# A change to a kernel

A Trainium2 kernel in Tile. Each change is traced through the code before it is run; then its result is given, and at the end why.

## The inputs

From the reference program:

~~~python
D_MODEL = 1024
BATCH = 1
SEQ = 1024
DEPTH = 2
N_EVEN = (DEPTH + 1) // 2
N_ODD = DEPTH // 2
ALPHA = (2 * DEPTH) ** 0.25
BETA = (8 * DEPTH) ** -0.25
LN_EPS = 1e-5
SC_WIDTH = D_MODEL
SC_KERNEL = 3
SSM_INNER = D_MODEL
SSM_HEADDIM = 64
SSM_HEADS = SSM_INNER // SSM_HEADDIM
SSM_GROUPS = 2
SSM_STATE = 128
SSM_CONV = 4
SSM_CHUNK = 128
SSM_XBC = SSM_INNER + 2 * SSM_GROUPS * SSM_STATE
MIX0_IN = 3 * SC_WIDTH + SSM_INNER + SSM_XBC + SSM_HEADS
MIX0_OUT = SC_WIDTH + SSM_INNER
FOX_HEADS = 16
FOX_HEADDIM = D_MODEL // FOX_HEADS
FOX_WIDTH = FOX_HEADS * FOX_HEADDIM
FOX_IN = 3 * FOX_WIDTH + FOX_HEADS
FOX_BLOCK = 128
D_FF = 2816
FFN_KERNEL = 3
kernel_name = 'hybrid_sconv_ssd_fox_deepnorm'
~~~

The reference program's inputs, by name, type and shape:

~~~text
x: float32 [1, 1024, 1024]
sc_ssm_w_in: float32 [1, 1024, 5648]
sc_conv_w: float32 [1, 3, 1024]
ssm_conv_w: float32 [1, 4, 1536]
ssm_conv_b: float32 [1, 1536]
ssm_dt_bias: float32 [1, 16]
ssm_a_log: float32 [1, 16]
ssm_d: float32 [1, 16]
ssm_norm_g: float32 [1, 1024]
sc_ssm_w_out: float32 [1, 2048, 1024]
fox_w_in: float32 [1, 1024, 3088]
fox_b_f: float32 [1, 16]
fox_w_out: float32 [1, 1024, 1024]
ffn_w_up: float32 [2, 1024, 5632]
ffn_conv_w: float32 [2, 3, 5632]
ffn_conv_b: float32 [2, 5632]
ffn_w_down: float32 [2, 2816, 1024]
ln_mix_g: float32 [2, 1024]
ln_mix_b: float32 [2, 1024]
ln_ffn_g: float32 [2, 1024]
ln_ffn_b: float32 [2, 1024]
~~~

## The kernel

This version passes the check below. Parts that the changes do not touch are left out, as marked.

~~~python
import math
from contextlib import ExitStack
from itertools import chain
import concourse.bass as bass
import concourse.tile as tile
from concourse import mybir
from concourse._compat import with_exitstack
from concourse.masks import make_identity
F32 = mybir.dt.float32
F32R = mybir.dt.float32r
BF16 = mybir.dt.bfloat16
AF = mybir.ActivationFunctionType
ALU = mybir.AluOpType
PSUM = bass.MemoryType.PSUM
DRAM = bass.MemoryType.DRAM
P = 128
L = 1024
D = 1024
NT = L // P
KD = D // P
NH = 16
DFF = 2816
NFF = DFF // P
ALPHA = 4.0 ** 0.25
EPS = 1e-5
MASKED = 1e38
LAG, VLAG = 2, 4
XLAG = 2
LEAD = 12
FILL, FILL7 = 36, 72
class Ring:
    def __init__(self, places):
        self.places, self.n = list(places), -1
    def __call__(self):
        self.n += 1
        return self.places[self.n % len(self.places)]
class Net:
    def __init__(self, ctx, tc, io):
        self.ctx, self.tc, self.nc, self.io = ctx, tc, tc.nc, io
        pool = lambda name, **k: ctx.enter_context(tc.tile_pool(name=name, **k))
        self.const = pool("const", bufs=1)
        self.xp = pool("xT", bufs=1)
        self.wp = pool("w", bufs=1)
        self.ps = pool("ps", bufs=1, space=PSUM)
        self.mm_next, self.after, self.late = 0, [], []
        self.low_engine = self.nc.vector
        self.dr = pool("dr", bufs=1, space=DRAM)
        self.small = pool("small", bufs=4)
        self.consts()
    def mm_ps(self):
        n, self.mm_next = self.mm_next, (self.mm_next + 1) % 3
        return self.ps.tile([P, L], F32, tag=f"mm{n}", name="mm")
    def sm_ps(self):
        return self.ps.tile([P, 512], F32, tag="sm", name="sm", bufs=2)
    def consts(self):
        nc, c, io = self.nc, self.const, self.io
        self.ident = c.tile([P, P], F32, name="ident")
        make_identity(nc, self.ident)
        self.tri = c.tile([P, P], F32, name="tri")
        nc.gpsimd.memset(self.tri, 1.0)
        nc.gpsimd.affine_select(out=self.tri, in_=self.tri, compare_op=ALU.is_ge, fill=0.0,
                                base=0, pattern=[[1, P]], channel_multiplier=-1)
        self.ones = c.tile([P, P], F32, name="ones")
        nc.gpsimd.memset(self.ones, 1.0)
        self.nhalf = c.tile([P, 16], F32, name="nhalf")
        nc.gpsimd.memset(self.nhalf, -0.5)
    def params(self):
        nc, c, io = self.nc, self.const, self.io
        def load(name, shape, src):
            t = c.tile(shape, F32, name=name)
            nc.sync.dma_start(t, src)
            return t
        self.ffn_cw = load("ffn_cw", [P, 2, 44, 3], io["ffn_conv_w"])
        self.ffn_cb = load("ffn_cb", [P, 2, 44], io["ffn_conv_b"])
        self.sc_cw = load("sc_cw", [P, 8, 3], io["sc_conv_w"])
        self.ssm_cw = load("ssm_cw", [P, 12, 4], io["ssm_conv_w"])
# ... lines 77 to 82 left out
        self.b_f = load("b_f", [P, NH], row(io["fox_b_f"]))
    def split(self, high, low, src, engine=None):
        self.nc.scalar.copy(high, src)
        (engine or self.nc.vector).tensor_sub(low, src, high.bitcast(F32))
    def raw(self, src):
        t = self.wp.tile([P, D], F32, tag="wraw", name="wraw", bufs=2)
        self.nc.sync.dma_start(t, src)
        return t
    def weight(self, src, into=None):
        h, l = into or [self.wp.tile([P, D], F32R, tag=t, name=t, bufs=2) for t in ("wh", "wl")]
        self.split(h, l, self.raw(src), self.low_engine)
        return h, l
    def pair(self, pool, tag, bufs):
        return [pool.tile([P, D], F32R, tag=tag + x, name=tag + x, bufs=bufs) for x in "hl"]
    def new_xT(self):
        self.xh = self.xp.tile([P, KD, L], F32R, tag="xh", name="xh")
        self.xl = self.xp.tile([P, KD, L], F32R, tag="xl", name="xl")
        self.fresh = 2
    def project(self, *srcs):
        nc = self.nc
        ws = [src if isinstance(src, (tuple, list)) else self.weight(src) for src in srcs]
        ps = [self.mm_ps() for _ in srcs]
        steps = [(half, k, t, n) for k in range(KD) for t in range(len(srcs)) for n in range(3) for half in range(2)]
        if self.fresh > 0:
            self.fresh -= len(srcs)
            steps.sort(key=lambda s: s[0])
        for half, k, t, n in steps:
            if half:
                while self.after:
                    self.after.pop(0)()
            h, l = ws[t]
            w, x = ((h, self.xh), (h, self.xl), (l, self.xh))[n]
            hs = slice(half * 512, half * 512 + 512)
            nc.tensor.matmul(ps[t][:, hs], lhsT=w[:, k * P:(k + 1) * P], rhs=x[:, k, hs],
                             start=(k == 0 and n == 0), stop=(k == KD - 1 and n == 2))
        return ps if len(srcs) > 1 else ps[0]
    def conv(self, out, ps, w, bias=None):
        nc = self.nc
        K = w.shape[-1]
        if bias is None:
            nc.scalar.activation(out, ps, AF.Copy, scale=w[:, K - 1:K])
        else:
            nc.scalar.activation(out, ps, AF.Identity, scale=w[:, K - 1:K], bias=bias)
        for s in range(1, K):
            nc.vector.scalar_tensor_tensor(out=out[:, s:], in0=ps[:, :L - s], scalar=w[:, K - 1 - s:K - s],
                                           in1=out[:, s:], op0=ALU.mult, op1=ALU.add)
    def big(self, pool, n, name, dtype=F32):
        return pool.tile([P, 2, L], dtype, tag=f"{pool.name}{n}", name=name)
    def two(self, *a):
        t = self.big(*a)
        return [t[:, 0, :], t[:, 1, :]]
    def new_combinations(self):
        flat = [self.xp.tile([P, KD, L], F32R, tag=t, name=t).rearrange("p k l -> p (k l)") for t in ("xh", "xl")]
        at = [f[:, n * 2048:(n + 1) * 2048] for f in flat for n in range(4)]
        at += [self.big(self.xe, n, "xc", F32R).rearrange("p k l -> p (k l)") for n in range(6)]
        at = [a.rearrange("p (k l) -> p k l", k=4) for a in at]
        self.xc = [(at[2 * m], at[2 * m + 1]) for m in range(7)]
    def to_xc(self, m, i, half):
        ps = self.sm_ps()
        for k in range(4):
            self.nc.tensor.transpose(ps[:, k * P:(k + 1) * P], half[:, k * P:(k + 1) * P], self.ident)
        ts = slice(i % 4 * P, i % 4 * P + P)
        h, l = self.xc[m]
        self.split(h[:, :, ts], l[:, :, ts], ps.rearrange("p (k t) -> p k t", k=4))
    def combine(self, i, r):
        V = self.nc.vector
        a, b = r[i], r[i + 4]
        lo, hi = slice(0, 512), slice(512, D)
        self.to_xc(2, i, b[:, hi])
        V.tensor_sub(a[:, lo], b[:, lo], a[:, lo])
        self.to_xc(3, i, a[:, lo])
        V.tensor_sub(b[:, lo], b[:, hi], b[:, lo])
        V.tensor_sub(a[:, hi], a[:, hi], b[:, hi])
        V.tensor_sub(b[:, hi], b[:, hi], a[:, lo])
        self.to_xc(4, i, b[:, hi])
        V.tensor_add(a[:, hi], a[:, hi], a[:, lo])
        self.late += [(5, i, b[:, lo]), (6, i, a[:, hi])]
    def late_combinations(self):
        while self.late:
            self.to_xc(*self.late.pop(0))
    def pair_a(self, a, ops):
        h, l = ops(), ops()
        self.split(h, l, a)
        return {n: (h[:, s], l[:, s]) for n, s in (("a11", slice(0, 512)), ("a12", slice(512, D)))}
    def pair_b(self, w, a, b, ops, sums):
        G = self.nc.gpsimd
        lo, hi = slice(0, 512), slice(512, D)
        s12, s34 = sums(), sums()
        G.tensor_tensor(s12[:, lo], b[:, lo], b[:, hi], op=ALU.add)
        G.tensor_tensor(s12[:, hi], s12[:, lo], a[:, lo], op=ALU.subtract)
        G.tensor_tensor(s34[:, lo], a[:, lo], b[:, lo], op=ALU.subtract)
        G.tensor_tensor(s34[:, hi], a[:, hi], s12[:, hi], op=ALU.subtract)
        def split(names, s):
            h, l = ops(), ops()
            self.split(h, l, s)
            w.update((n, (h[:, c], l[:, c])) for n, c in zip(names, (lo, hi)))
        split(("s1", "s2"), s12)
        bb = ops()
        self.split(bb[:, lo], bb[:, hi], b[:, hi])
        w["a22"] = bb[:, lo], bb[:, hi]
        yield
        split(("s3", "s4"), s34)
    def multiply(self, bank, w, m, more=False):
        x = self.xc[m]
        steps = [(k, n) for k in range(4) for n in range(3)]
        for k, n in steps:
            a, b = ((0, 0), (0, 1), (1, 0))[n]
            self.nc.tensor.matmul(bank, lhsT=w[a][:, k * P:(k + 1) * P], rhs=x[b][:, k, :],
                                  start=not more and (k, n) == steps[0], stop=(k, n) == steps[-1],
                                  skip_group_check=True)
    def pair_begin(self, w, c):
        xy = self.mm_ps()
        x, y = xy[:, :512], xy[:, 512:]
        self.multiply(x, w["a11"], 0)
        self.multiply(y, w["a12"], 1)
        self.nc.scalar.copy(c[:, 0, :], x)
        self.nc.vector.tensor_add(c[:, 0, :], c[:, 0, :], y)
        return x
    def pair_end(self, w, c, x, sixth_late):
# ... lines 202 to 204 left out
        def p5():
            self.multiply(z, w["s1"], 3)
            nc.scalar.copy(c[:, 3, :], z)
        def p7():
            self.multiply(v, w["s3"], 5)
            V.tensor_add(c[:, 3, :], c[:, 3, :], v)
        def p6():
            self.multiply(x, w["s2"], 4, more=True)
            nc.scalar.copy(c[:, 1:3, :], x.unsqueeze(1).broadcast_to([P, 2, 512]))
            V.tensor_add(c[:, 3, :], c[:, 3, :], x)
        def p3():
            self.multiply(z, w["s4"], 2, more=True)
# ... lines 217 to 219 left out
        V.tensor_add(c[:, 1:3, :], c[:, 1:3, :], zv.rearrange("p (a b) -> p a b", a=2))
    def down(self, ys, ws, evac, late=0, order=range(NT), lag=XLAG):
        nc = self.nc
        n = len(ys)
        blocks = [order[:3]] + [[i] for i in order[3:]] if late else [[i] for i in order]
        after = self.after
        for block in blocks:
            ps = {i: self.mm_ps() for i in block}
            for js in (range(n - late), range(n - late, n)):
                for i in block:
                    for j in js:
                        (yh, yl), (wh, wl) = ys[j], ws[j]
                        for m, (y, w) in enumerate(((yh, wh), (yh, wl), (yl, wh))):
                            for hs in (slice(0, 512), slice(512, D)):
                                nc.tensor.matmul(ps[i][:, hs], lhsT=y[:, i * P:(i + 1) * P], rhs=w[:, hs],
                                                 start=(j == 0 and m == 0), stop=(j == n - 1 and m == 2))
            while len(after) > lag - 1:
                after.pop(0)()
            after += [then for then in [evac(i, ps[i]) for i in block] if then]
# ... lines 239 to 252 left out
    def inv_sqrt(self, out, var, n):
        v = self.small.tile([P, n], F32, tag="isq", name="isq")
        self.nc.vector.tensor_scalar_add(v, var, EPS)
        self.nc.gpsimd.tensor_tensor(out, v, self.nhalf[:, :n], op=ALU.pow)
    def thin_weight(self, src, into):
        nc = self.nc
        raw = self.wp.tile([P, KD, P], F32, tag="wraw", name="wraw", bufs=2)
        nc.gpsimd.memset(raw, 0.0)
        nc.sync.dma_start(raw[:, :, :NH], src)
        self.split(*into, raw.rearrange("p k c -> p (k c)"))
        return into
    def token_major_16(self, ps, t):
        nc = self.nc
        nc.scalar.copy(t[:NH], ps[:NH])
        tp = self.sm_ps()
        for i in range(NT):
            nc.tensor.transpose(tp[:, i * NH:(i + 1) * NH], t[:NH, i * P:(i + 1) * P], self.ident[:NH, :NH])
        return tp
    def ln_params(self, pool, g, b, tag=None):
        t = [pool.tile([P, D], F32, name=n, **(dict(tag=tag, bufs=2) if tag else {})) for n in ("lng", "lnb")]
        for x, src in zip(t, (g, b)):
            self.nc.sync.dma_start(x, src.broadcast_to([P, D]))
        return t
    def layer_norm(self, r, ps, rsum, lg, lb, spare=None):
        nc, V = self.nc, self.nc.vector
        t = lambda name: self.small.tile([P, 1], F32, tag=name, name=name)
        nm, sq, rs = t("nm"), t("sq"), t("rs")
        V.tensor_scalar_mul(nm, rsum, -1.0 / D)
        squares, y = (ps, r) if spare is None else (spare, ps)
        nc.scalar.activation(squares, r, AF.Square, bias=nm, accum_out=sq)
        V.scalar_tensor_tensor(out=y, in0=r, scalar=nm, in1=lg, op0=ALU.add, op1=ALU.mult)
        V.tensor_scalar(sq, sq, 1.0 / D, EPS, op0=ALU.mult, op1=ALU.add)
        nc.gpsimd.tensor_tensor(rs, sq, self.nhalf[:, :1], op=ALU.pow)
        V.scalar_tensor_tensor(out=r, in0=y, scalar=rs, in1=lb, op0=ALU.mult, op1=ALU.add)
    def to_xT(self, i, r):
        nc = self.nc
        ts = slice(i * P, (i + 1) * P)
        for q in range(2):
            ps = self.sm_ps()
            for k in range(4):
                nc.tensor.transpose(ps[:, k * P:(k + 1) * P], r[:, (4 * q + k) * P:(4 * q + k + 1) * P], self.ident)
            ks = slice(4 * q, 4 * q + 4)
            self.split(self.xh[:, ks, ts], self.xl[:, ks, ts], ps.rearrange("p (k t) -> p k t", k=4))
    def ffn(self, layer, r, last):
        nc, tc, io = self.nc, self.tc, self.io
        xh, xl = self.xh, self.xl
        with tc.tile_pool(name=f"ffn{layer}", bufs=1) as fp:
            lg, lb = self.ln_params(fp, io["ln_ffn_g"][layer], io["ln_ffn_b"][layer])
            rsum = self.small.tile([P, NT], F32, tag="rsum", name="rsum", bufs=1)
            def up(j):
                t, begun = [], []
                if j == 0:
                    begun = self.project(*[io["ffn_w_up"][layer, c] for c in (j, NFF + j)])
                for c in (j, NFF + j):
                    ps = begun.pop(0) if begun else self.project(io["ffn_w_up"][layer, c])
                    a = fp.tile([P, L], F32, tag="ug", name="ug", bufs=4)
                    self.conv(a, ps, self.ffn_cw[:, layer, c], self.ffn_cb[:, layer, c:c + 1])
                    t.append(a)
                u, g = t
                nc.scalar.activation(g, g, AF.Silu)
                nc.vector.tensor_mul(u, u, g)
                h, l = self.pair(fp, "y", 4)
                self.split(h, l, u)
                return h, l
            spare = fp.tile([P, D], BF16, name="spare")
            ys = []
            groups = [range(g, g + 2) for g in range(0, NFF - 4, 2)] + [range(NFF - 4, NFF)]
            for group in groups:
                first, final = group[0] == 0, group[-1] == NFF - 1
                while len(ys) < min(group[-1] + 2, NFF):
                    ys.append(up(len(ys)))
                ws = []
                for n, j in enumerate(group):
                    into = self.pair(fp, "w", 3) if n < 3 else \
                        [fp.tile([P, D], F32R, tag="ug", name="w" + x, bufs=4) for x in "hl"]
                    ws.append(self.weight(io["ffn_w_down"][layer, j], into))
                if final and not last:
                    self.new_xT()
                def evac(i, ps):
                    nc.vector.scalar_tensor_tensor(out=r[i], in0=r[i], scalar=ALPHA if first else 1.0, in1=ps,
                                                   op0=ALU.mult, op1=ALU.add,
                                                   **({"accum_out": rsum[:, i:i + 1]} if final else {}))
                    if final:
                        self.layer_norm(r[i], ps, rsum[:, i:i + 1], lg, lb, spare if i > 4 else None)
                        if last:
                            nc.sync.dma_start(io["out"][i * P:(i + 1) * P, :], r[i])
                        else:
                            return lambda: self.to_xT(i, r[i])
                self.down([ys[j] for j in group], ws, evac, late=1 if final else 0)
    def ffn_pairs(self, layer):
        nc, tc, io = self.nc, self.tc, self.io
        V = nc.vector
        y_d = self.dr.tile([NFF, P, L], F32, name="y_d")
        ops = Ring(self.two(self.eb, 3, "wo", F32R))
        second = Ring([self.wp.tile([P, L], F32R, tag="wl", name="wo", bufs=2) for _ in range(2)])
        sums = Ring(self.two(self.eb, 2, "ws"))
        cs = Ring([self.big(self.eb, n, "c").rearrange("p k l -> p (k l)").rearrange("p (a b) -> p a b", a=4)
                   for n in range(2)])
        wide = {t: [self.wp.tile([P, L], F32, tag=t, name=n, bufs=2) for n in ns]
                for t, ns in (("wraw", ("wr", "wr")), ("wh", ("wr", "ug")), ("wl", ("ug", "ug")))}
        raws = Ring(wide["wraw"] + wide["wh"][:1])
        ug = Ring(wide["wh"][1:] + wide["wl"])
        def raw(c, t=None):
            t = raws() if t is None else t
            nc.sync.dma_start(t, io["ffn_w_up"][layer, c])
            return t
        def gate(j, c):
            flat = c.rearrange("p a b -> p (a b)")
            u, g = ug(), ug()
            for a, n, s in ((u, j, slice(0, L)), (g, NFF + j, slice(L, 2 * L))):
                self.conv(a, flat[:, s], self.ffn_cw[:, layer, n], self.ffn_cb[:, layer, n:n + 1])
            nc.scalar.activation(g, g, AF.Silu)
            V.tensor_mul(u, u, g)
            nc.sync.dma_start(y_d[j], u)
        a = [raw(0), raw(1)]
        w = [self.pair_a(t, o) for t, o in zip(a, (ops, second))]
        c = [cs(), cs()]
        third, last_of_half, fourth = self.after
        last_of_half()
        x = [self.pair_begin(w[0], c[0])]
        third()
        self.late_combinations()
        fourth()
        self.after.clear()
        self.late_combinations()
        ops.places += [self.rp.tile([P, L], F32R, tag=f"r{i}", name="wo") for i in (0, 4, 1, 5, 2, 6, 3, 7)]
        for _ in self.pair_b(w[0], a[0], raw(NFF), ops, sums):
            pass
        x.append(self.pair_begin(w[1], c[1]))
        then = self.pair_b(w[1], a[1], raw(NFF + 1), ops, sums)
        next(then)
        for j in range(NFF):
            if 2 <= j + 1 < NFF:
                a, b = raw(j + 1), raw(NFF + j + 1)
                w.append(self.pair_a(a, ops))
                then = self.pair_b(w[j + 1], a, b, ops, sums)
                next(then)
            self.pair_end(w[j], c[j], x[j], j == 0)
            next(then, None)
            if 2 <= j + 1 < NFF:
                c.append(cs())
                x.append(self.pair_begin(w[j + 1], c[j + 1]))
            gate(j, c[j])
        *staged, last = [self.wp.tile([P, D], F32, tag=t, name="raw", bufs=2) for t in ("wraw", "wraw", "wh", "wh")]
        staged = Ring(staged)
        rsum = self.small.tile([P, NT], F32, tag="rsum", name="rsum", bufs=1)
        spare = self.spare
        of = lambda pool, n: self.two(pool, n, "yw", F32R)
        fours = lambda a: [a[n:n + 4] for n in range(0, len(a), 4)]
        side = lambda: fours([t for n in range(6) for t in of(self.xe, n)] + of(self.eb, 0) + of(self.eb, 1))
        corner = lambda: [of(self.eb, 2) + of(self.eb, 3)]
        def centre(*tags):
            t = [self.xp.tile([P, KD, L], F32R, tag=t, name="yw" + t) for t in tags]
            return fours([a[:, k, :] for a in t for k in range(KD)])
        groups = [lambda: centre("xh", "xl"), side, lambda: centre("xh") + corner(), side,
                  lambda: centre("xl") + corner(), side]
        done = 0
        for n, places in enumerate(groups):
            begins, final = n == 0, n == len(groups) - 1
            ys, ws = [], []
            for place in places():
                for into, src in ((ys, y_d[done]), (ws, io["ffn_w_down"][layer, done])):
                    raw = staged()
                    nc.sync.dma_start(raw, src)
                    h, l = place[2 * (into is ws):][:2]
                    self.split(h, l, raw)
                    into.append((h, l))
                done += 1
            if begins:
                staged.places.append(last)
                r = [self.rp.tile([P, D], F32, tag=f"r{i}", name=f"r{i}") for i in range(NT)]
                for i in range(NT):
                    nc.sync.dma_start(r[i], self.x_d[i * P:(i + 1) * P, :])
            if final:
                lg, lb = self.two(self.eb, 2, "ln")
                nc.sync.dma_start(lg, io["ln_ffn_g"][layer].broadcast_to([P, D]))
                nc.sync.dma_start(lb, io["ln_ffn_b"][layer].broadcast_to([P, D]))
                self.new_xT()
            def evac(i, ps):
                V.scalar_tensor_tensor(out=r[i], in0=r[i], scalar=ALPHA if begins else 1.0, in1=ps,
                                       op0=ALU.mult, op1=ALU.add,
                                       **({"accum_out": rsum[:, i:i + 1]} if final else {}))
                if final:
                    self.layer_norm(r[i], ps, rsum[:, i:i + 1], lg, lb, spare if i > 4 else None)
                    return lambda: self.to_xT(i, r[i])
            self.down(ys, ws, evac, late=2 if begins else 1 if final else 0)
        assert done == NFF
        return r
    def mixer0(self):
        nc, tc, io = self.nc, self.tc, self.io
        V = nc.vector
        win = io["sc_ssm_w_in"]
        self.new_xT()
        self.fresh = 0
        first = []
        for k in range(KD):
            if k < 2:
                first.append(self.weight(win[32 + k]))
            raw = self.rp.tile([P, L], F32, tag=f"r{k}", name="xraw")
            nc.sync.dma_start(raw, io["xT"][k])
            self.split(self.xh[:, k, :], self.xl[:, k, :], raw)
        ya_d = self.dr.tile([8, P, L], F32, name="ya_d")
        acs_d = self.dr.tile([P, P], F32, name="acs_d")
        u_d = self.dr.tile([8, P, L], F32, name="u_d")
        self.x_d = self.dr.tile([L, D], F32, name="x_d")
        halves = lambda t: [t[:, :512], t[:, 512:]]
        cv = Ring(self.two(self.eb, 0, "cv"))
        if True:
            xs = [self.rp.tile([P, D], F32, tag=f"r{c}", name=f"xs{c}") for c in range(NT)]
            if True:
                rest = self.two(self.xe, 1, "Rx")
                rx, xdts = rest[:1], Ring(halves(rest[1]))
                bcs = self.two(self.xe, 2, "bc") + self.two(self.xe, 3, "bc")
                btoks = self.two(self.xe, 4, "btok")
                rest = self.two(self.xe, 5, "xy")
                xdds, yos = Ring(halves(rest[0])), Ring(halves(rest[1]))
                rest = self.two(self.eb, 2, "S")
# ... lines 470 to 486 left out
                ea = self.small.tile([P, NH], F32, tag="ea", name="ea", bufs=1)
# ... lines 488 to 533 left out
                def ssd(c, g):
# ... lines 535 to 540 left out
                    R = Rs()
# ... lines 542 to 570 left out
                    if c < NT - 1:
                        S = Ss[g]()
# ... lines 573 to 591 left out
            rstd = self.const.tile([P, 16], F32, name="rstd")
            def inv_rms(g, total):
                qps = self.sm_ps()
                for i in range(NT):
                    nc.tensor.matmul(qps[:, i:i + 1], lhsT=total[:, i * P:(i + 1) * P], rhs=self.ones[:, 0:1],
                                     start=True, stop=True)
                ms = self.small.tile([P, NT], F32, tag="ms", name="ms", bufs=1)
                V.tensor_scalar_mul(ms, qps[:, :NT], 1.0 / 512)
                self.inv_sqrt(rstd[:, g * NT:(g + 1) * NT], ms, NT)
# ... lines 601 to 619 left out
            r = [self.rp.tile([P, D], F32, tag=f"r{i}", name=f"r{i}") for i in range(NT)]
# ... lines 621 to 623 left out
            weights = lambda: [self.wp.tile([P, D], F32R, tag=t, name="yw", bufs=2) for t in ("wh", "wl")]
            rsum = self.small.tile([P, NT], F32, tag="rsum", name="rsum", bufs=1)
            x_d = self.x_d
            self.spare = self.eb.tile([P, D], BF16, tag="spare", name="spare")
            def operands(chunks, places, stage=self.raw):
                ys, ws = [], []
                for j, (y, w) in zip(chunks, places, strict=True):
                    h, l = y
                    raw = stage(ya_d[j] if j < 8 else u_d[j - 8])
                    if j < 8:
                        self.split(h, l, raw)
                    else:
                        gcol = self.norm_g[:, j - 8:j - 7]
                        nc.scalar.activation(h, raw, AF.Copy, scale=gcol)
                        V.scalar_tensor_tensor(out=l, in0=raw, scalar=gcol, in1=h.bitcast(F32),
                                               op0=ALU.mult, op1=ALU.subtract)
                    ys.append((h, l))
                    h, l = w
                    self.split(h, l, stage(io["sc_ssm_w_out"][j]))
                    ws.append((h, l))
                return ys, ws
            def evac(i, ps):
                if g == 0:
                    V.scalar_tensor_tensor(out=r[i], in0=r[i], scalar=ALPHA, in1=ps, op0=ALU.mult, op1=ALU.add)
                elif g < 3:
                    k = (g - 1) * NT + i
                    V.scalar_tensor_tensor(out=r[i], in0=ps, scalar=rstd[:, k:k + 1], in1=r[i],
                                           op0=ALU.mult, op1=ALU.add)
                else:
                    V.scalar_tensor_tensor(out=r[i], in0=r[i], scalar=1.0, in1=ps, op0=ALU.mult, op1=ALU.add,
                                           accum_out=rsum[:, i:i + 1])
                    self.layer_norm(r[i], ps, rsum[:, i:i + 1], lg, lb, self.spare if i in (3, 6, 7) else None)
                    nc.sync.dma_start(x_d[i * P:(i + 1) * P, :], r[i])
                    def then():
                        if i < 4:
                            self.to_xc(0, i, r[i][:, :512])
                            self.to_xc(1, i, r[i][:, 512:])
                        else:
                            self.combine(i - 4, r)
                    return then
            g = 0
            X, E = [lambda n, pool=pool: of(pool, n) for pool in (self.xe, self.eb)]
            places = [(X(0), X(1)), (X(2), X(3)), (X(4), X(5))]
            self.down(*operands(range(3), places), evac)
            inv_rms(1, total)
            g = 1
            centre = [self.xp.tile([P, KD, L], F32R, tag=t, name="yw" + t) for t in ("xh", "xl")]
            places = [([t[:, k, :] for t in centre], [t[:, k + 4, :] for t in centre]) for k in range(4)]
            self.down(*operands(range(8, 12), places), evac)
            g = 2
            places = [(X(0), X(1)), (X(2), X(3)), (X(4), X(5)), (E(0), E(1))]
            self.down(*operands(range(12, 16), places), evac)
            g = 3
            lg, lb = self.two(self.eb, 1, "ln")
            nc.sync.dma_start(lg, io["ln_mix_g"][0].broadcast_to([P, D]))
            nc.sync.dma_start(lb, io["ln_mix_b"][0].broadcast_to([P, D]))
            centre = [self.xp.tile([P, KD, L], F32, tag=t, name="raw" + t) for t in ("xh", "xl")]
            staged = Ring([t[:, k, :] for k in range(5) for t in centre])
            def stage(src):
                t = staged()
                nc.sync.dma_start(t, src)
                return t
            raws = [self.wp.tile([P, D], F32R, tag="wraw", name="yw", bufs=2) for _ in range(2)]
            places = [(E(3), raws), (E(2), weights()), (X(2), X(3)), (X(4), X(5)), (E(0), weights())]
            final = operands(range(3, 8), places, stage)
            self.new_combinations()
            self.down(*final, evac, late=3, order=[0, 4, 1, 5, 2, 6, 3, 7], lag=XLAG + 1)
        return r
    def attention(self, r_in):
        nc, tc, io = self.nc, self.tc, self.io
        V = nc.vector
        win = io["fox_w_in"]
        x_d = self.x_d
        o_d = self.o_d = self.dr.tile([8, P, L], F32, name="o_d")
        cum_d = self.dr.tile([NH, NT, P], F32, name="cum_d")
        for i in range(NT):
            nc.sync.dma_start(x_d[i * P:(i + 1) * P, :], r_in[i])
        with tc.tile_pool(name="fox", bufs=1) as fp:
            scratch = [t[:, n * P:(n + 1) * P] for t in
                       [self.rp.tile([P, L], F32, tag=f"r{k}", name="scratch") for k in (6, 7)] for n in range(5)]
            tmp = scratch.pop
            mask = tmp()
            nc.gpsimd.memset(mask, 0.0)
            nc.gpsimd.affine_select(out=mask, in_=mask, compare_op=ALU.is_ge, fill=MASKED,
                                    base=0, pattern=[[-1, P]], channel_multiplier=1)
            maskr = fp.tile([P, P], BF16, name="maskr")
            V.tensor_copy(maskr, mask)
            identr = fp.tile([P, P], BF16, name="identr")
            V.tensor_copy(identr, self.ident)
            fps = self.token_major_16(self.project(self.thin_weight(io["fox_w_f"], [self.wp.tile([P, D], F32R, tag=t, name=t, bufs=2) for t in ("wh", "wl")])), self.rp.tile([P, L], F32, tag="r5", name="t16"))
            fl = tmp()
            chead = lambda a: a.rearrange("p (c h) -> p c h", h=NH)
            V.tensor_add(chead(fl), chead(fps[:, :P]), self.b_f.unsqueeze(1).broadcast_to([P, NT, NH]))
            lp = self.log1p_exp_neg_abs(fl, [tmp() for _ in range(4)])
            V.tensor_scalar_min(fl, fl, 0.0)
            lf = tmp()
            V.scalar_tensor_tensor(out=lf, in0=lp, scalar=-2.0, in1=fl, op0=ALU.mult, op1=ALU.add)
            cps = self.sm_ps()
            before = tmp()
# ... lines 723 to 740 left out
            def evacuations(pr, kind, n, ps):
                h = half[n]
                if n == 0:
                    if kind == "v":
                        tiles[pr, "v"] = fp.tile([P, NT, 2, P], F32R, tag="v", name="v", bufs=2)
                    elif kind == "k":
                        tiles[pr, "kl"] = [fp.tile([P, L], F32R, tag="kl", name="kl", bufs=3) for _ in range(2)]
                        tiles[pr, "kh"] = [fp.tile([P, L], F32R, tag="kh", name="kh", bufs=3) for _ in range(2)]
                    else:
                        tiles[pr, "q"] = [fp.tile([P, L], F32R, tag="q", name="q", bufs=3) for _ in range(2)]
                if kind == "v":
                    vc, v = fp.tile([P, 512], F32, tag="vc", name="vc", bufs=1), tiles[pr, "v"]
# ... lines 753 to 802 left out
            def rotating(name, slots):
                n = ring[name] = ring.get(name, -1) + 1
                pool, tag = slots[n % len(slots)]
                return pool.tile([P, L], F32, tag=tag, name=name)
            bias, probs, out = {}, {}, {}
            def scores(pr, e, i):
# ... lines 809 to 822 left out
                mn = self.small.tile([P, 1], F32, tag="mn", name="mn")
                V.tensor_tensor_reduce(out=s[:, :n], in0=wide[:, :n], in1=cb[:, :n], op0=ALU.add, op1=ALU.min,
                                       scale=1.0, scalar=3e38, accum_out=mn)
                sm = self.small.tile([P, 1], F32, tag="sum", name="sum", bufs=8)
# ... lines 827 to 830 left out
            def weigh(pr, e, i):
                g = i // 2
                if i % 2 == 0:
                    out[pr, e, g] = [self.rp.tile([P, 4, 256], F32R, tag=f"r{n}", name="p") if g % 2 == 0 else
                                     fp.tile([P, 4, 256], F32R, tag="p", name="p", bufs=4)
# ... lines 836 to 846 left out
            def values(pr, e, g):
                v = tiles[pr, "v"]
                pt = out.pop((pr, e, g))
                if (e, g) == (0, 0):
                    out[pr] = self.rp.tile([P, L], F32, tag="r6", name="o")
# ... lines 852 to 858 left out
                ot = fp.tile([64, 256], F32, tag="vc", name="ot", bufs=1)
# ... lines 860 to 868 left out
            def output_projection():
                yh, yl = [self.xp.tile([P, KD, L], F32R, tag=t, name="y" + t) for t in ("xh", "xl")]
# ... lines 871 to 877 left out
                for i in range(NT):
# ... lines 879 to 891 left out
                    if i in rests:
                        j = rests[i]
                        y, w = lefts[j] = places_of(j)
                        for into, src in ((y, o_d[j]), (w, io["fox_w_out"][j])):
                            raw = self.rp.tile([P, L], F32, tag="r7", name="late")
# ... lines 897 to 900 left out
            def places_of(j):
                own = lambda tag, bufs: fp.tile([P, L], F32R, tag=tag, name="late", bufs=bufs)
                weights = lambda: [self.wp.tile([P, D], F32R, tag=t, name="late", bufs=2) for t in ("wh", "wl")]
                if j == 4:
                    t = [own("q", 3), own("kh", 3)] + weights()
                elif j == 5:
                    v = fp.tile([P, 2, L], F32R, tag="v", name="late", bufs=2)
# ... lines 908 to 915 left out
            owed = 0
            def fill(until=None):
                nonlocal owed
                while (owed >= 1) if until is None else not until <= done:
                    next(steps, None)
                    owed -= 1
            for n in range(len(items) + VLAG):
                tasks, share = [], 0
                if n < len(items):
                    pr, e, i = items[n]
                    fill({(pr, kind, h) for kind in "kq" for h in range(1 + i // 4)})
                    if n == 0:
                        owed = LEAD
                    share = (FILL if pr < 7 else FILL7) * (i + 1) / 72
                    tasks.append(scores(pr, e, i))
                if 0 <= n - LAG < len(items):
                    tasks.append(weigh(*items[n - LAG]))
                if n >= VLAG and items[n - VLAG][2] % 2:
                    pr, e, i = items[n - VLAG]
                    fill({(pr, "v", h) for h in range(1 + i // 4)})
                    tasks.append(values(pr, e, i // 2))
                for task in tasks:
                    for part in task:
                        fill()
                        owed += share * part / len(tasks)
            for _ in steps:
                pass
            self.weight(io["fox_w_out"][7], lefts[7][1])
            ys, ws = zip(*(lefts[j] for j in range(4, 8)))
            r = [self.rp.tile([P, D], F32, tag=f"r{i}", name=f"r{i}") for i in range(NT)]
            for i in range(NT):
                nc.sync.dma_start(r[i], x_d[i * P:(i + 1) * P, :])
            lg, lb = [fp.tile([P, D], F32, tag=t, name=t) for t in ("s2", "cb1")]
            nc.sync.dma_start(lg, io["ln_mix_g"][1].broadcast_to([P, D]))
            nc.sync.dma_start(lb, io["ln_mix_b"][1].broadcast_to([P, D]))
            rsum = self.small.tile([P, NT], F32, tag="rsum", name="rsum", bufs=1)
            self.new_xT()
            def evac(i, ps):
                V.scalar_tensor_tensor(out=r[i], in0=r[i], scalar=1.0, in1=ps, op0=ALU.mult, op1=ALU.add,
                                       accum_out=rsum[:, i:i + 1])
                self.layer_norm(r[i], ps, rsum[:, i:i + 1], lg, lb)
                return lambda: self.to_xT(i, r[i])
            self.down(ys, ws, evac, late=1)
        return r
    def run(self):
        self.rp = self.ctx.enter_context(self.tc.tile_pool(name="r", bufs=1))
        with self.tc.tile_pool(name="xe", bufs=1) as self.xe, self.tc.tile_pool(name="eb", bufs=1) as self.eb:
            self.mixer0()
            r = self.ffn_pairs(0)
        r = self.attention(r)
        self.ffn(1, r, True)
@with_exitstack
def trunk(ctx, tc, io):
    Net(ctx, tc, io).run()
def _inputs(a):
    import numpy as np
    c = np.ascontiguousarray
    cols = lambda w: c(w.reshape(8, P, -1, P).transpose(2, 1, 0, 3).reshape(-1, P, D))
    rows = lambda w: c(w.reshape(-1, P, w.shape[-1]))
    by_ch = lambda w: c(w.reshape(-1, w.shape[-1] // P, P).transpose(2, 1, 0))
    thin = lambda w: c(w.reshape(8, P, NH).transpose(1, 0, 2))
    x = a["x"][0]
    w0, w1 = a["sc_ssm_w_in"][0], a["fox_w_in"][0]
# ... lines 979 to 1004 left out
def build(arrays):
    import concourse.bacc as bacc
    nc = bacc.Bacc("TRN2", target_bir_lowering=False, num_devices=1)
    io = {n: nc.dram_tensor(f"in_{n}", a.shape, mybir.dt.from_np(a.dtype), kind="ExternalInput").ap()
          for n, a in arrays.items()}
    io["out"] = nc.dram_tensor("out", (L, D), F32, kind="ExternalOutput").ap()
    with tile.TileContext(nc) as tc:
        trunk(tc, io)
    return nc
def kernel(**inputs):
    import numpy as np
    from concourse.bass_utils import run_bass_kernel_spmd
    arrays = _inputs({n: np.asarray(a) for n, a in inputs.items()})
    nc = build(arrays)
    r = run_bass_kernel_spmd(nc, [{f"in_{n}": a for n, a in arrays.items()}], core_ids=[0])
    return r.results[0]["out"].reshape(1, L, D)
~~~

## The check

Each version is built for the chip and then run in the instruction-level simulator with its race detector on. The run must end, and the outputs must be finite and agree with the reference within bounds. A version can fail by a data race, a semaphore race, a deadlock, NaN or inf, wrong values, a read of memory that it has not written, or a refusal by the build. The simulator fills memory that was never written with NaN and refuses most reads of bytes that still belong to an earlier tile. Tile gives a tile its slot at its first write; tiles of one tag take their slots in the order in which the code first writes them, while other ready work may be reordered; a deadlock over slots is found when the kernel is built. The race detector takes semaphore waits and drains, with what follows from them, as order. Queue order serves between TensorE's matmuls and transposes, except in the row-tile case below; on another engine it does not order a compute instruction's write after an earlier compute instruction's read, whatever the distance. It also counts as data races, when nothing orders them, two engines on one PSUM bank and 32-partition quadrant, reads included; two matmuls from different row tiles of one tiling mode into one bank and quadrant; and two Pool instructions in which different Q7 cores both read or both write the same 16 partitions, the cores being counted from each operand's start partition. A wait on an engine's compute instruction covers its earlier compute instructions. Most reads of SBUF or PSUM bytes last written under another tensor's name are refused, padding included.

## Change 1, to the kernel above

~~~diff
--- before.py
+++ after.py
@@ -42,7 +42,7 @@
         self.xp = pool("xT", bufs=1)
         self.wp = pool("w", bufs=1)
         self.ps = pool("ps", bufs=1, space=PSUM)
-        self.mm_next, self.after, self.late = 0, [], []
+        self.mm_next, self.after, self.late, self.xc = 0, [], [], []
         self.low_engine = self.nc.vector
         self.dr = pool("dr", bufs=1, space=DRAM)
         self.small = pool("small", bufs=4)
@@ -132,11 +132,14 @@
         t = self.big(*a)
         return [t[:, 0, :], t[:, 1, :]]
     def new_combinations(self):
+        self.xc = []
         flat = [self.xp.tile([P, KD, L], F32R, tag=t, name=t).rearrange("p k l -> p (k l)") for t in ("xh", "xl")]
-        at = [f[:, n * 2048:(n + 1) * 2048] for f in flat for n in range(4)]
-        at += [self.big(self.xe, n, "xc", F32R).rearrange("p k l -> p (k l)") for n in range(6)]
-        at = [a.rearrange("p (k l) -> p k l", k=4) for a in at]
-        self.xc = [(at[2 * m], at[2 * m + 1]) for m in range(7)]
+        self.add_combinations([f[:, n * 2048:(n + 1) * 2048] for f in flat for n in range(4)])
+    def side_combinations(self):
+        self.add_combinations([self.big(self.xe, n, "xc", F32R).rearrange("p k l -> p (k l)") for n in range(6)])
+    def add_combinations(self, places):
+        at = [a.rearrange("p (k l) -> p k l", k=4) for a in places]
+        self.xc += zip(at[::2], at[1::2])
     def to_xc(self, m, i, half):
         ps = self.sm_ps()
         for k in range(4):
@@ -154,9 +157,18 @@
         V.tensor_sub(b[:, lo], b[:, hi], b[:, lo])
         V.tensor_sub(a[:, hi], a[:, hi], b[:, hi])
         V.tensor_sub(b[:, hi], b[:, hi], a[:, lo])
-        self.to_xc(4, i, b[:, hi])
         V.tensor_add(a[:, hi], a[:, hi], a[:, lo])
+        if len(self.xc) > 4:
+            self.to_xc(4, i, b[:, hi])
+        else:
+            self.late.append((4, i, b[:, hi]))
         self.late += [(5, i, b[:, lo]), (6, i, a[:, hi])]
+    def combinations_of(self, i, r):
+        if i < 4:
+            self.to_xc(0, i, r[i][:, :512])
+            self.to_xc(1, i, r[i][:, 512:])
+        else:
+            self.combine(i - 4, r)
     def late_combinations(self):
         while self.late:
             self.to_xc(*self.late.pop(0))
@@ -293,56 +305,13 @@
                 nc.tensor.transpose(ps[:, k * P:(k + 1) * P], r[:, (4 * q + k) * P:(4 * q + k + 1) * P], self.ident)
             ks = slice(4 * q, 4 * q + 4)
             self.split(self.xh[:, ks, ts], self.xl[:, ks, ts], ps.rearrange("p (k t) -> p k t", k=4))
-    def ffn(self, layer, r, last):
-        nc, tc, io = self.nc, self.tc, self.io
-        xh, xl = self.xh, self.xl
-        with tc.tile_pool(name=f"ffn{layer}", bufs=1) as fp:
-            lg, lb = self.ln_params(fp, io["ln_ffn_g"][layer], io["ln_ffn_b"][layer])
-            rsum = self.small.tile([P, NT], F32, tag="rsum", name="rsum", bufs=1)
-            def up(j):
-                t, begun = [], []
-                if j == 0:
-                    begun = self.project(*[io["ffn_w_up"][layer, c] for c in (j, NFF + j)])
-                for c in (j, NFF + j):
-                    ps = begun.pop(0) if begun else self.project(io["ffn_w_up"][layer, c])
-                    a = fp.tile([P, L], F32, tag="ug", name="ug", bufs=4)
-                    self.conv(a, ps, self.ffn_cw[:, layer, c], self.ffn_cb[:, layer, c:c + 1])
-                    t.append(a)
-                u, g = t
-                nc.scalar.activation(g, g, AF.Silu)
-                nc.vector.tensor_mul(u, u, g)
-                h, l = self.pair(fp, "y", 4)
-                self.split(h, l, u)
-                return h, l
-            spare = fp.tile([P, D], BF16, name="spare")
-            ys = []
-            groups = [range(g, g + 2) for g in range(0, NFF - 4, 2)] + [range(NFF - 4, NFF)]
-            for group in groups:
-                first, final = group[0] == 0, group[-1] == NFF - 1
-                while len(ys) < min(group[-1] + 2, NFF):
-                    ys.append(up(len(ys)))
-                ws = []
-                for n, j in enumerate(group):
-                    into = self.pair(fp, "w", 3) if n < 3 else \
-                        [fp.tile([P, D], F32R, tag="ug", name="w" + x, bufs=4) for x in "hl"]
-                    ws.append(self.weight(io["ffn_w_down"][layer, j], into))
-                if final and not last:
-                    self.new_xT()
-                def evac(i, ps):
-                    nc.vector.scalar_tensor_tensor(out=r[i], in0=r[i], scalar=ALPHA if first else 1.0, in1=ps,
-                                                   op0=ALU.mult, op1=ALU.add,
-                                                   **({"accum_out": rsum[:, i:i + 1]} if final else {}))
-                    if final:
-                        self.layer_norm(r[i], ps, rsum[:, i:i + 1], lg, lb, spare if i > 4 else None)
-                        if last:
-                            nc.sync.dma_start(io["out"][i * P:(i + 1) * P, :], r[i])
-                        else:
-                            return lambda: self.to_xT(i, r[i])
-                self.down([ys[j] for j in group], ws, evac, late=1 if final else 0)
-    def ffn_pairs(self, layer):
+    def ffn_pairs(self, layer, last):
         nc, tc, io = self.nc, self.tc, self.io
         V = nc.vector
         y_d = self.dr.tile([NFF, P, L], F32, name="y_d")
+        if len(self.xc) == 4:
+            self.side_combinations()
+            self.spare = self.eb.tile([P, D], BF16, tag="spare", name="spare")
         ops = Ring(self.two(self.eb, 3, "wo", F32R))
         second = Ring([self.wp.tile([P, L], F32R, tag="wl", name="wo", bufs=2) for _ in range(2)])
         sums = Ring(self.two(self.eb, 2, "ws"))
@@ -427,14 +396,18 @@
                 lg, lb = self.two(self.eb, 2, "ln")
                 nc.sync.dma_start(lg, io["ln_ffn_g"][layer].broadcast_to([P, D]))
                 nc.sync.dma_start(lb, io["ln_ffn_b"][layer].broadcast_to([P, D]))
-                self.new_xT()
+                if not last:
+                    self.new_xT()
             def evac(i, ps):
                 V.scalar_tensor_tensor(out=r[i], in0=r[i], scalar=ALPHA if begins else 1.0, in1=ps,
                                        op0=ALU.mult, op1=ALU.add,
                                        **({"accum_out": rsum[:, i:i + 1]} if final else {}))
                 if final:
                     self.layer_norm(r[i], ps, rsum[:, i:i + 1], lg, lb, spare if i > 4 else None)
-                    return lambda: self.to_xT(i, r[i])
+                    if last:
+                        nc.sync.dma_start(io["out"][i * P:(i + 1) * P, :], r[i])
+                    else:
+                        return lambda: self.to_xT(i, r[i])
             self.down(ys, ws, evac, late=2 if begins else 1 if final else 0)
         assert done == NFF
         return r
@@ -654,13 +627,7 @@
                                            accum_out=rsum[:, i:i + 1])
                     self.layer_norm(r[i], ps, rsum[:, i:i + 1], lg, lb, self.spare if i in (3, 6, 7) else None)
                     nc.sync.dma_start(x_d[i * P:(i + 1) * P, :], r[i])
-                    def then():
-                        if i < 4:
-                            self.to_xc(0, i, r[i][:, :512])
-                            self.to_xc(1, i, r[i][:, 512:])
-                        else:
-                            self.combine(i - 4, r)
-                    return then
+                    return lambda: self.combinations_of(i, r)
             g = 0
             X, E = [lambda n, pool=pool: of(pool, n) for pool in (self.xe, self.eb)]
             places = [(X(0), X(1)), (X(2), X(3)), (X(4), X(5))]
@@ -687,6 +654,7 @@
             places = [(E(3), raws), (E(2), weights()), (X(2), X(3)), (X(4), X(5)), (E(0), weights())]
             final = operands(range(3, 8), places, stage)
             self.new_combinations()
+            self.side_combinations()
             self.down(*final, evac, late=3, order=[0, 4, 1, 5, 2, 6, 3, 7], lag=XLAG + 1)
         return r
     def attention(self, r_in):
@@ -949,21 +917,25 @@
             nc.sync.dma_start(lg, io["ln_mix_g"][1].broadcast_to([P, D]))
             nc.sync.dma_start(lb, io["ln_mix_b"][1].broadcast_to([P, D]))
             rsum = self.small.tile([P, NT], F32, tag="rsum", name="rsum", bufs=1)
-            self.new_xT()
+            self.new_combinations()
             def evac(i, ps):
                 V.scalar_tensor_tensor(out=r[i], in0=r[i], scalar=1.0, in1=ps, op0=ALU.mult, op1=ALU.add,
                                        accum_out=rsum[:, i:i + 1])
                 self.layer_norm(r[i], ps, rsum[:, i:i + 1], lg, lb)
-                return lambda: self.to_xT(i, r[i])
-            self.down(ys, ws, evac, late=1)
-        return r
+                nc.sync.dma_start(x_d[i * P:(i + 1) * P, :], r[i])
+                return lambda: self.combinations_of(i, r)
+            self.down(ys, ws, evac, late=1, order=[0, 4, 1, 5, 2, 6, 3, 7], lag=XLAG + 1)
     def run(self):
         self.rp = self.ctx.enter_context(self.tc.tile_pool(name="r", bufs=1))
-        with self.tc.tile_pool(name="xe", bufs=1) as self.xe, self.tc.tile_pool(name="eb", bufs=1) as self.eb:
+        pools = lambda n: (self.tc.tile_pool(name=f"xe{n}", bufs=1), self.tc.tile_pool(name=f"eb{n}", bufs=1))
+        xe, eb = pools(0)
+        with xe as self.xe, eb as self.eb:
             self.mixer0()
-            r = self.ffn_pairs(0)
-        r = self.attention(r)
-        self.ffn(1, r, True)
+            r = self.ffn_pairs(0, False)
+        self.attention(r)
+        xe, eb = pools(1)
+        with xe as self.xe, eb as self.eb:
+            self.ffn_pairs(1, True)
 @with_exitstack
 def trunk(ctx, tc, io):
     Net(ctx, tc, io).run()
~~~

### Trace

1. The hunks, in order.
 - `__init__`: `self.xc` starts as `[]`.
 - `new_combinations` now resets the list and takes only `xh`/`xl`. `side_combinations` adds six `xe` tiles, and `add_combinations` pairs the places.
 - `combine`: `to_xc(4, ...)` moves below the `tensor_add` on `a[:, hi]`, and is deferred to `self.late` when `len(self.xc) <= 4`. `combinations_of` is the old closure as a method.
 - `ffn` is removed. `ffn_pairs(layer, last)` adds the side places and a `spare` when `len(self.xc) == 4`, skips `new_xT` when last, and stores `r[i]` to `out`.
 - `mixer0`: evac uses the method, and `side_combinations` is called at once.
 - `attention`: `new_combinations` replaces `new_xT`, each `r[i]` goes to `x_d`, order and lag change, and nothing is returned.
 - `run`: pools `xe0/eb0`, then `xe1/eb1`.

2. Is the list of places the same for layer 0? Each of `xh` and `xl` is 8 x 1024 = 8192 elements, so four slices of 2048 each give eight places. `zip(at[::2], at[1::2])` makes four pairs, the old `(at[2m], at[2m+1])` for m = 0..3. The six `xe` places make m = 4, 5, 6. `mixer0` calls both methods before `down`, so the list has 7 entries there; `combine` takes the immediate branch, and `ffn_pairs(0, False)` sees 7, so it keeps the mixer's `self.spare`, made in the still open `eb0`.

3. Does moving `to_xc(4)` change its data? It transposes `b[:, hi]`, last written by `V.tensor_sub(b[:, hi], b[:, hi], a[:, lo])`. The line now ahead of it, `V.tensor_add(a[:, hi], a[:, hi], a[:, lo])`, writes only `a[:, hi]`. The values are equal.

4. Does the attention's `down` leave three closures, as `third, last_of_half, fourth = self.after` demands? With `late=1` the blocks are [0,4,1], [5], [2], [6], [3], [7], and lag is 3, so `while len(after) > 2` pops.
 - After block one the list is 0,4,1.
 - Block 5 pops 0, leaving 4,1,5. Block 2 pops 4, so `combine(0)` runs. Block 6 pops 1. Block 3 pops 5, so `combine(1)` runs. Block 7 pops 2.
 - The end state is 6, 3, 7.

 Was the list empty beforehand? Layer 0's `down` with lag 2 leaves two `to_xT` closures; the attention's first `project` empties them at `while self.after`. The unpack therefore receives exactly 6, 3, 7: `combine(2)`, the halves of row block 3, `combine(3)`.

5. Are inputs of each closure ready and unspoiled? `combine(0)` needs r[0] and r[4] normalized; both evacuations are in block one. It overwrites `a[:, lo]` of r[0], which `to_xc(0, 0, ...)` reads; that closure was popped one earlier, so it is earlier in the program and the tile's write-after-read dependency orders it. The new `nc.sync.dma_start(x_d[...], r[i])` reads r[i] before the in-place change as well. That is a DMA against VectorE, which queue order would not cover; the dependency Tile records on the tile puts a wait there.

6. The deferred entries. At the end of `down`, `self.late` holds (4,0), (5,0), (6,0), (4,1), (5,1), (6,1), views of r0, r4, r1, r5. In `ffn_pairs`, `side_combinations` runs at the top, so `self.xc` has 7 entries before any pop. `third()` then runs `combine(2)` with immediate `to_xc(4, 2, ...)`, and `late_combinations` handles indices 4, 5, 6. `fourth()` and a second call finish i = 3. So xc[4], xc[5] and xc[6] get all four token blocks before `pair_end`. Could `r` be overwritten first? The `ops.places +=` allocation of the r tags comes after the second `late_combinations()`, and no later line writes the old r tiles.

7. Is xc[0] and xc[1] complete for `pair_begin(w[0], c[0])`? Blocks 0, 1 and 2 were popped inside `down`; block 3 is `last_of_half()`, one line earlier. `multiply` reads `x[b][:, k, :]` for all 512 columns, all written. xc[2] and xc[3] come from `combine` 0..3, the last in `fourth()`, ahead of `pair_end`.

8. Slots of `xh` and `xl` during the attention's `down`: do `to_xc` writes collide with operands still being read? The removed `new_xT()` took the same two tags at the same spot and wrote them inside the same `down`. The printed `places_of` lines for j = 4 and the start of j = 5 name `q`, `kh`, `v` and `wp` tags; the rest is left out. The new first writes (of `xh` in block 5's pop, of `xl` in block 2's) depend on the same releases of `yh, yl` that the old writes needed.

9. PSUM. Tags `mm0..2` are two banks each and `sm` is two banks, eight in all, unchanged. `to_xc` uses one `sm` bank where `to_xT` used one for each of its two `q` steps. `pair_begin`'s `mm_ps` slot is released by an earlier `layer_norm`, with no dependence on a pending closure. No slot cycle appears.

10. Pools. `fox` closes before `xe1` and `eb1` open, so their tiles may reuse its bytes. Do pending closures touch `fox`? They use `r`, `sm`, `ident`, and `xc`: `xp` and the new `xe1`. `lg, lb` in `fox` are read only by evacuations, all emitted before. So the writes into `ops` (`eb1`, n = 3) wait only for finished consumers. Sizes: six tags of 8192 bytes plus four of 8192 plus 2048 for `spare`, 83968 bytes, the same set layer 0 already holds with the same outer pools; nothing larger is live in layer 1. The sum of `const` cannot be formed, `params` being partly left out.

11. Tags in `wp`. The attention's last users of `wh` and `wl` are operands of `down`; its last `wraw` tile is read by the `split` in `weight`. `second` (two `wl`) is read in `pair_begin(w[1], ...)`. The later `wl` tiles are first written from `gate(0)` on: there u = second `wh`, g = first new `wl`, after that read. No cycle.

12. DRAM. `y_d` is made twice under one tag with one buffer; layer 0's last reads are in its final group, and layer 1 writes y_d[j] for all 22 j before `y_d[done]` is read. `x_d` rows are loaded into r, then rewritten by the evac after its sums; `ffn_pairs` reads them at `begins`. The written value is the normalized r, as the residual needs.

13. `last`: evac returns None, filtered by `if then`; the `out` store follows `layer_norm`. Skipping `new_xT` leaves the xp tags unused. `spare` is a write-only target of Square, with `y = ps`. Operands are of kinds already in the kernel: ScalarE and VectorE on PSUM, GpSimd on SBUF only.

14. Are layer 1's values right? Weight and conv indexing use `[layer, c]` in both the removed `ffn` and `ffn_pairs`, so the layout matches unless the left-out `_inputs` lines differ by layer. The seven-product form adds cancellation in the last layer too, with high and low operand parts kept; the margin cannot be computed here.

15. Weighing: no fault was found. The riskiest new access is the deferred read of `b[:, hi]` through `self.late` across the pool change, closed by `late_combinations()` standing before `ops.places +=` and after `side_combinations()`. Remaining doubt lies in rounding and unseen lines. The forecast is a pass.

Verdict before the run: it passes the check (chance of passing: 83 in 100).

### Result

The version deadlocked.

~~~text
DeadlockException: Deadlock detected!
Tile ywxh_3875 (needed by I-3879, InstActivation from kernel.py::610) is waiting for a slot of tag 'xh' of pool 'xT' (bufs=1); all of that tag's slots are held by xh_93.
Tile wraw_3885 (needed by I-3886, InstDMACopy from kernel.py::89) is waiting for a slot of tag 'wraw' (without tag= or offset=, a tile's tag is its name) of pool 'w' (bufs=2); all of that tag's slots are held by wraw_3877, wraw_3881.
If the tiles on a line above must be live at the same time, raise bufs= for their tag or give some of them another tag.
  line 990, in kernel: nc = build(arrays)
  line 983, in build: with tile.TileContext(nc) as tc:
~~~

## Trying a fix

The message says that `ywxh_3875`, first written by the `AF.Copy` activation at line 610 in `operands` of `mixer0`, waits for tag `xh`, held by `xh_93`; `wraw_3885` waits behind `wraw_3877` and `wraw_3881`. `xh_93` is the first `new_xT` tile. The change gives `ffn_pairs` a parameter `last`, but its line `*staged, last = [...]` rebinds that name to a tile. The added `if not last:` is then false in layer 0 too, so `new_xT()` is skipped and `self.xh` stays `xh_93`. The attention's `project` reads it, later than `ywxh_3875` needs its slot. The evacuation's `if last:` is spoiled likewise, storing `out` and returning no `to_xT`. A repair must keep the flag intact; renaming the staging tile at both its uses cures both branches.

~~~diff
--- before.py
+++ after.py
@@ -363,5 +363,5 @@
                 x.append(self.pair_begin(w[j + 1], c[j + 1]))
             gate(j, c[j])
-        *staged, last = [self.wp.tile([P, D], F32, tag=t, name="raw", bufs=2) for t in ("wraw", "wraw", "wh", "wh")]
+        *staged, extra = [self.wp.tile([P, D], F32, tag=t, name="raw", bufs=2) for t in ("wraw", "wraw", "wh", "wh")]
         staged = Ring(staged)
         rsum = self.small.tile([P, NT], F32, tag="rsum", name="rsum", bufs=1)
@@ -389,5 +389,5 @@
                 done += 1
             if begins:
-                staged.places.append(last)
+                staged.places.append(extra)
                 r = [self.rp.tile([P, D], F32, tag=f"r{i}", name=f"r{i}") for i in range(NT)]
                 for i in range(NT):
~~~

With `last` left boolean, layer 0 makes fresh `xh` and `xl` tiles and returns its `to_xT` closures, so `xh_93` has no reader after the first projections and frees its slot. The rename adds no tile or byte. The risk is a second fault hidden so far: slots or space where `xe1` and `eb1` follow `fox`, left-out attention lines, or the rounding of the seven products in layer 1. Those paths repeat layer 0's, so a pass is expected. Chance of passing: 84 in 100.

The patched version passed the check.

The pass confirms that the rebound flag caused the deadlock and that the patched version, not run on a chip, meets the check. The patch cures the fault; it adds no wait of its own and gives up nothing of the change. Renaming the parameter at its tests would serve as well. "Those paths repeat layer 0's" is false of the deferral: layer 0 holds seven pairs and never appends `(4, i, b[:, hi])`.

## Why change 1 failed

A Python name has one binding per function scope, so a test reads the latest assignment, not the argument. With `bufs=1`, a tag's next tile waits for every accessor of the tile before it, late ones included. Before the change `ffn_pairs` had the same local `last` but no such parameter, and it called `new_xT()` unconditionally in its final group.

On a chip. The build stops while the instructions are being ordered, so no program exists and nothing reaches a chip.

The trace in hindsight. Step 13 went wrong. "`last`: evac returns None, filtered by `if then`" covers only the layer-1 meaning and assumes that the parameter still holds its argument at the test. Searching the printed body of `ffn_pairs` for `last` finds `*staged, last =` ahead of both tests. Step 1 listed the new parameter without looking for existing bindings.

Step 4 is false for the failing version too: "Layer 0's `down` with lag 2 leaves two `to_xT` closures". There evac returns None, so none are left; the patched version leaves the two. The step's count of three for attention's own `down` holds in both.

Step 8 compared only attention's own `xh` allocation and never asked which tile attention's `project` reads through `self.xh`. The byte sum of 83968 in step 10 and the place counts in step 2 recount correctly.

To carry over. When a change adds a parameter to a long function, search the body for every assignment to that name that can run before a test of it, tests inside loops and closures included. Where the flag guards a tile's re-creation, ask which older tile a later reader would keep alive in a `bufs=1` tag.
